# A change to a kernel

A Trainium2 kernel in Tile for eight cores. Each change is traced through the code before it is run; then its result is given, and at the end why.

## The inputs

From the reference program:

~~~python
D_MODEL = 1024
BATCH = 1
SEQ = 2048
DEPTH = 1
CHUNK = 64
A_LEFT_CHUNKS = 8
A_BAND = (A_LEFT_CHUNKS + 1) * CHUNK
HEAD_DIM = 64
MIX_WIDTH = D_MODEL
A_HEADS = 8
A_WIDTH = A_HEADS * HEAD_DIM
B_HEADS = 4
B_WIDTH = B_HEADS * 2 * HEAD_DIM
A_MAX_REL = 128
A_REL_SIZE = 2 * A_MAX_REL + 1
T5_BUCKETS = 32
T5_MAX_DIST = 128
D_FF = 2816
CONV_WIDTH = 3
Q_BLOCK = 128
RMS_EPS = 1e-6
IN_COLS = 3 * A_WIDTH + 3 * B_WIDTH
kernel_name = "hybrid_chunked_diff_convffn_trunk"
_drawn_inputs = setup_float32
def setup_float32(seed: int = 0) -> dict:
    key = jax.random.key(0)
    ks = jax.random.split(key, 20)
    f32 = jnp.float32
    nrm = lambda k, shape, scale: (jax.random.normal(k, shape, f32) * scale)
    return {
        "x": nrm(ks[0], (BATCH, SEQ, D_MODEL), 1.0),
        "attn_norm_g": 1.0 + nrm(ks[1], (DEPTH, D_MODEL), 0.02),
        "w_in": nrm(ks[2], (DEPTH, D_MODEL, IN_COLS), D_MODEL ** -0.5),
        "a_rel_bias": nrm(ks[3], (DEPTH, A_HEADS, A_REL_SIZE), 0.2),
        "t5_bias": nrm(ks[4], (T5_BUCKETS, 2 * B_HEADS), 0.2),
        "lambda_q1": nrm(ks[5], (DEPTH, HEAD_DIM), 0.1),
        "lambda_k1": nrm(ks[6], (DEPTH, HEAD_DIM), 0.1),
        "lambda_q2": nrm(ks[7], (DEPTH, HEAD_DIM), 0.1),
        "lambda_k2": nrm(ks[8], (DEPTH, HEAD_DIM), 0.1),
        "subln_g": 1.0 + nrm(ks[9], (DEPTH, 2 * HEAD_DIM), 0.02),
        "w_out": nrm(ks[10], (DEPTH, MIX_WIDTH, D_MODEL), MIX_WIDTH ** -0.5),
        "ffn_norm_g": 1.0 + nrm(ks[11], (DEPTH, D_MODEL), 0.02),
        "w_up": nrm(ks[12], (DEPTH, D_MODEL, 2 * D_FF), D_MODEL ** -0.5),
        "conv_w": nrm(ks[13], (DEPTH, CONV_WIDTH, 2 * D_FF), CONV_WIDTH ** -0.5),
        "conv_b": nrm(ks[14], (DEPTH, 2 * D_FF), 0.02),
        "w_down": nrm(ks[15], (DEPTH, D_FF, D_MODEL), D_FF ** -0.5),
        "final_norm_g": 1.0 + nrm(ks[16], (D_MODEL,), 0.02),
    }
def setup_float32(seed=0):
    import zlib
    import numpy as np
    out = dict(_drawn_inputs(seed))
    spreads = {}
    factors = {'a_rel_bias': 6.279,
     'lambda_q1': 8.0,
     'lambda_k2': 2.745,
     'subln_g': 4.618,
     'ffn_norm_g': 4.076,
     'conv_b': 4.297,
     'final_norm_g': 2.86}
    for name, (base, spread) in spreads.items():
        noise = np.random.default_rng([zlib.crc32(name.encode()), seed]).standard_normal(out[name].shape)
        drawn = base * np.exp(spread * noise) if base else spread * noise
        out[name] = __import__('jax').numpy.asarray(drawn.astype(out[name].dtype))
    for name, factor in factors.items():
        out[name] = (out[name] * factor).astype(out[name].dtype)
    return out
def setup_inputs():
    return {k: jnp.asarray(v).astype(jnp.bfloat16) for k, v in setup_float32(0).items()}
~~~

## The kernel

This version passes the check below.

~~~python
import numpy as np
import concourse.bass as bass
from concourse import mybir
from concourse.masks import make_identity
from contextlib import ExitStack
BF = mybir.dt.bfloat16
F32 = mybir.dt.float32
I32 = mybir.dt.int32
AF = mybir.ActivationFunctionType
OP = mybir.AluOpType
AX = mybir.AxisListType
CORES = ("core_a", "core_b", "hbm")
GROUPS = [list(range(8))]
S, D, DFF = 2048, 1024, 2816
NT = S // 128
EPS = 1e-6
STARTS = [(-90, 14), (-63, 13), (-45, 12), (-31, 11), (-22, 10), (-15, 9), (-11, 8), (-7, 7), (-6, 6), (-5, 5), (-4, 4), (-3, 3), (-2, 2), (-1, 1), (0, 0), (1, 17), (2, 18), (3, 19), (4, 20), (5, 21), (6, 22), (7, 23), (8, 24), (12, 25), (16, 26), (23, 27), (32, 28), (46, 29), (64, 30), (91, 31)]
N1 = 12
ND = 12
NORM2_MAX = 400.0
BIAS_MAX = 20.0
def t5_bucket_of_rel(rel):
    b = 15
    for lo, bb in STARTS:
        if rel >= lo:
            b = bb
    return b
def input_shard_spec():
    return {
        "a_rel_bias": (None, CORES, None),
        "t5_bias": (None, CORES),
    }
def kernel(tc, ins, outs):
    nc = tc.nc
    out = outs[0]
    x = ins["x"][0]
    pid = nc.partition_id()
    onehot_np = np.zeros((32, 384), np.float32)
    for j in range(383):
        onehot_np[t5_bucket_of_rel(127 - j), j] = 1.0
    onehot_np[15, 383] = 1.0
    onehot_d = nc.inline_tensor(onehot_np, name="t5_onehot")
    par_np = np.zeros((8, 2), np.float32)
    for c in range(8):
        par_np[c, c % 2] = 1.0
    par_d = nc.inline_tensor(par_np, name="parity")
    with ExitStack() as top:
        top.enter_context(tc.manual_schedule())
        const = top.enter_context(tc.sbuf_pool(name="const", bufs=1))
        wpool = top.enter_context(tc.sbuf_pool(name="wpool", bufs=1))
        dram = top.enter_context(tc.tile_pool(name="dram", bufs=1, space=bass.MemoryType.DRAM))
        wup1 = wpool.tile([128, 8, 2, N1 * 128], BF, name="wup1")
        wupv = ins["w_up"][0].rearrange("(k p) (h c) -> k p h c", p=128, h=2)
        ident = const.tile([128, 128], BF, name="ident")
        identf = const.tile([128, 128], F32, name="identf")
        ones_bf = const.tile([128, 128], BF, name="ones_bf")
        onesf = const.tile([1, 128], F32, name="onesf")
        eps_t = const.tile([128, 1], F32, name="eps_t")
        colv = const.tile([128, 2, 128], F32, name="colv")
        gat = const.tile([128, 8], F32, name="gat")
        gfin = const.tile([128, D], BF, name="gfin")
        neglam = const.tile([128, 1], F32, name="neglam")
        par = const.tile([128, 2], F32, name="par")
        x2T = const.tile([128, 8, 2, 130], BF, name="x2T")
        h2T = const.tile([128, 8, 2, 130], BF, name="h2T")
        mhalf = const.tile([128, 4], F32, name="mhalf")
        nc.vector.memset(mhalf[:], -0.5)
        zcol = const.tile([128, 1], F32, name="zcol")
        att = ExitStack()
        ap_ = att.enter_context(tc.sbuf_pool(name="ap", bufs=1))
        wout = ap_.tile([128, 8, D], BF, name="wout")
        xown = ap_.tile([128, 8, 2, 130], BF, name="xown")
        OT = [ap_.tile([128, 8, 2, 130], BF, name=f"OT{h}") for h in range(2)]
        Oin = [ap_.tile([128, 8, 2, 130], BF, name=f"Oin{h}", tag="Oin", bufs=1) for h in range(1)]
        qs = ExitStack()
        qp = qs.enter_context(tc.sbuf_pool(name="qp", bufs=1))
        QT = qp.tile([128, S], BF, name="QT")
        KT = qp.tile([128, 2, S], BF, name="KT")
        V = qp.tile([128, NT, 194], BF, name="V")
        Est = qp.tile([128, 2, 256], BF, name="Est")
        n4 = qp.tile([128, NT, 4], F32, name="n4")
        bchk = qp.tile([128, 1], F32, name="bchk")
        sc = [qp.tile([128, 1], F32, name=f"sc{g}") for g in range(4)]
        pr = ExitStack()
        xp = pr.enter_context(tc.sbuf_pool(name="xp", bufs=1, side="right"))
        pss = ExitStack()
        ps = pss.enter_context(tc.psum_pool(name="ps", bufs=1))
        xT = xp.tile([128, 8, 2064], BF, name="xT")
        win = xp.tile([128, 8, 448], BF, name="win")
        rstd = xp.tile([128, NT], F32, name="rstd")
        ss = xp.tile([128, NT], F32, name="ss")
        sv = xp.tile([128, 2, 128], BF, name="sv")
        sva = xp.tile([8, 128], BF, name="sva")
        rows = xp.tile([128, 2, 384], BF, name="rows")
        rows_d = dram.tile([2, 128, 384], BF, name="rows_d")
        wk = pr.enter_context(tc.sbuf_pool(name="wk", bufs=2, side="right"))
        oh = wk.tile([32, 384], F32, name="oh", bufs=1)
        nc.sync.dma_start(out=oh[:], in_=onehot_d[:])
        t5s = wk.tile([32, 1], BF, name="t5s", bufs=1)
        nc.sync.dma_start(out=t5s[:], in_=ins["t5_bias"][:, :])
        rel = wk.tile([128, 257], BF, name="rel", bufs=1)
        nc.sync.dma_start(out=rel[:], in_=ins["a_rel_bias"][0].to_broadcast([128, 257]))
        nc.scalar.preload_act_table_set("natural_log_exp_and_others")
        w3 = ins["w_in"][0].rearrange("(k p) (s c) -> p k s c", p=128, c=512)
        wv = win[:, :, 0:384].rearrange("p k (s h c) -> p k s h c", s=3, h=2)
        nc.scalar.dma_start(out=win[:, :, 320:448], in_=w3[:, :, 5, bass.ds((pid // 2) * 128, 128)])
        for s_ in range(3):
            nc.scalar.dma_start(out=wv[:, :, s_, 0, :], in_=w3[:, :, s_, bass.ds(pid * 64, 64)])
        for s_ in range(2):
            nc.scalar.dma_start(out=wv[:, :, s_, 1, :], in_=w3[:, :, 3 + s_, bass.ds(pid * 64, 64)])
        bounds = [0, 256, 512, 1024, 1536, 2048]
        for a_, b_ in zip(bounds, bounds[1:]):
            nc.sync.dma_start_transpose(xT[:, :, 16 + a_ : 16 + b_], x[a_:b_, :])
        nc.gpsimd.dma_start(out=sva[:], in_=ins["attn_norm_g"][0].rearrange("(t p) -> t p", p=128))
        make_identity(nc, ident[:])
        nc.vector.tensor_copy(identf[:], ident[:])
        nc.vector.memset(ones_bf[:], 1.0)
        nc.vector.memset(onesf[:], 1.0)
        nc.vector.memset(eps_t[:], EPS)
        nc.vector.memset(xT[:, :, 0:16], 0.0)
        nc.vector.memset(V[:, :, 0:1], 1.0)
        nc.vector.memset(V[:, :, 193:194], 1.0)
        nc.vector.memset(sv[:], 0.0)
        nc.vector.memset(OT[0][:, 0, :, 0:2], 0.0)
        nc.vector.memset(KT[64:128, 0, :], 0.0)
        nc.vector.memset(KT[0:64, 1, :], 0.0)
        nc.sync.dma_start(out=par[:], in_=par_d[bass.ds(pid, 1), :].to_broadcast([128, 2]))
        nc.sync.dma_start(out=sv[0:44, 0, :], in_=ins["conv_w"][0, 0].rearrange("(t p) -> t p", p=128))
        nc.sync.dma_start(out=sv[44:88, 0, :], in_=ins["conv_w"][0, 1].rearrange("(t p) -> t p", p=128))
        nc.sync.dma_start(out=sv[0:44, 1, :], in_=ins["conv_w"][0, 2].rearrange("(t p) -> t p", p=128))
        nc.sync.dma_start(out=sv[44:88, 1, :], in_=ins["conv_b"][0].rearrange("(t p) -> t p", p=128))
        nc.sync.dma_start(out=sv[96:104, 0, :], in_=ins["ffn_norm_g"][0].rearrange("(t p) -> t p", p=128))
        nc.sync.dma_start(out=sv[104:105, 0, :], in_=ins["subln_g"][0:1, :])
        lv = wk.tile([128, 4, 64], BF, name="lv", bufs=1)
        for i, nme in enumerate(("lambda_q1", "lambda_k1", "lambda_q2", "lambda_k2")):
            nc.sync.dma_start(out=lv[:, i, :], in_=ins[nme][0:1, :].to_broadcast([128, 64]))
        nc.sync.dma_start(out=wout[:], in_=ins["w_out"][0].rearrange("(k p) c -> p k c", p=128))
        nc.sync.dma_start(out=gfin[:], in_=ins["final_norm_g"][:].rearrange("(o n) -> o n", o=1).to_broadcast([128, D]))
        for k in range(8):
            nc.sync.dma_start(out=wup1[:, k], in_=wupv[k, :, :, 0 : N1 * 128])
        pga = ps.tile([128, 8], BF, name="pga", tag="w", bufs=5)
        nc.tensor.transpose(pga[:], sva[:], ident[0:8, 0:8])
        nc.vector.tensor_copy(gat[:], pga[:])
        def bias_strips():
            t5f = wk.tile([32, 128], F32, name="t5f", bufs=1)
            nc.vector.tensor_copy(t5f[:], t5s[:].to_broadcast([32, 128]))
            pw = ps.tile([128, 384], F32, name="pw", tag="w", bufs=5)
            nc.tensor.matmul(pw[:], lhsT=t5f[:], rhs=oh[:], start=True, stop=True)
            bd = wk.tile([128, 2, 384], F32, name="bd", bufs=1)
            far = wk.tile([128, 2], F32, name="far", bufs=1)
            nc.vector.tensor_copy(far[:, 0:1], rel[:, 256:257])
            nc.vector.tensor_copy(far[:, 1:2], pw[:, 383:384])
            nc.vector.memset(bd[:, 0, :], 0.0)
            nc.vector.tensor_scalar(bd[:, 0, 0:256], rel[:, 1:257], far[:, 0:1], None, op0=OP.subtract)
            nc.vector.tensor_scalar(bd[:, 1, :], pw[:], far[:, 1:2], None, op0=OP.subtract)
            bmx = wk.tile([128, 1], F32, name="bmx", bufs=1)
            bmn = wk.tile([128, 1], F32, name="bmn", bufs=1)
            bdf = bd[:].rearrange("p a b -> p (a b)")
            nc.vector.tensor_reduce(bmx[:], bdf, axis=AX.X, op=OP.max)
            nc.vector.tensor_reduce(bmn[:], bdf, axis=AX.X, op=OP.min)
            nc.vector.scalar_tensor_tensor(bchk[:], bmn[:], -1.0, bmx[:], op0=OP.mult, op1=OP.max)
            nc.vector.tensor_scalar(bchk[:], bchk[:], NORM2_MAX / BIAS_MAX, None, op0=OP.mult)
            nc.vector.tensor_scalar(bd[:], bd[:], BIAS_MAX, None, op0=OP.min)
            nc.scalar.activation(rows[:], bd[:], AF.Exp)
            nc.gpsimd.dma_start(out=rows_d[:].rearrange("a p b -> p a b"), in_=rows[:])
            for a in range(2):
                base = rows_d[a, :, 127:383]
                src = bass.AP(base.tensor, base.offset, [[383, 128], [1, 256]])
                nc.gpsimd.dma_start(out=Est[:, a, :], in_=src)
        def scale_win():
            for k in range(8):
                nc.vector.tensor_scalar(win[:, k, :], win[:, k, :], gat[:, k : k + 1], None, op0=OP.mult)
        def squares(p):
            xs = xT[:, :, 16 + p * 256 : 16 + (p + 1) * 256]
            xq = wk.tile([128, 8, 256], BF, name="xq", tag="xq", bufs=2)
            nc.scalar.activation(xq[:, 0:3, :], xs[:, 0:3, :], AF.Square)
            nc.vector.tensor_tensor(xq[:, 3:8, :], xs[:, 3:8, :], xs[:, 3:8, :], op=OP.mult)
            return xq
        def rms(p, xq):
            pr_ = ps.tile([128, 2], F32, name="pr", tag="w", bufs=5)
            for j in range(2):
                for k in range(8):
                    nc.tensor.matmul(
                        pr_[:, j : j + 1], lhsT=xq[:, k, j * 128 : (j + 1) * 128], rhs=ones_bf[:, 0:1],
                        start=j == 0 and k == 0, stop=k == 7, skip_group_check=True,
                    )
            sl = slice(p * 2, p * 2 + 2)
            nc.vector.tensor_scalar(ss[:, sl], pr_[:], 1.0 / D, EPS, op0=OP.mult, op1=OP.add)
            nc.gpsimd.tensor_tensor(rstd[:, sl], ss[:, sl], mhalf[:, 0:2], op=OP.pow)
        def proj_mm(t):
            pp = ps.tile([128, 448], F32, name="pp", tag="w", bufs=5)
            for k in range(8):
                nc.tensor.matmul(
                    pp[:], lhsT=xT[:, k, 16 + t * 128 : 16 + (t + 1) * 128], rhs=win[:, k, :],
                    start=k == 0, stop=k == 7,
                )
            qk = wk.tile([128, 256], BF, name="qk", tag="qk", bufs=3)
            nc.vector.tensor_scalar(qk[:], pp[:, 0:256], rstd[:, t : t + 1], None, op0=OP.mult)
            nc.scalar.activation(V[:, t, 1:193], pp[:, 256:448], AF.Copy, scale=rstd[:, t : t + 1])
            return qk
        def proj_tr(t, qk):
            pqk = ps.tile([128, 2, 128], BF, name="pqk", tag="w", bufs=5)
            for h in range(2):
                nc.tensor.transpose(pqk[:, h, :], qk[:, h * 128 : (h + 1) * 128], ident[:])
            cs = slice(t * 128, (t + 1) * 128)
            nc.vector.tensor_copy(QT[:, cs], pqk[:, 0, :])
            nc.vector.tensor_copy(KT[0:64, 0, cs], pqk[0:64, 1, :])
            nc.scalar.copy(KT[64:128, 1, cs], pqk[64:128, 1, :])
            qq = wk.tile([128, 256], F32, name="qq", tag="qq", bufs=2)
            nc.gpsimd.tensor_tensor(qq[:], qk[:], qk[:], op=OP.mult)
            return qq
        def norms(t, qq):
            nc.vector.reduce_sum(n4[:, t, :], qq[:].rearrange("p (a b) -> p a b", a=4), axis=AX.X)
        def guard(g):
            mx = wk.tile([128, 1], F32, name="mx", tag="mx", bufs=2)
            m1 = wk.tile([1, 1], F32, name="m1", tag="m1", bufs=2)
            def a():
                nc.vector.tensor_reduce(
                    mx[:], n4[:, 0 : 4 * g + 4, :].rearrange("p a b -> p (a b)"), axis=AX.X, op=OP.max
                )
                nc.vector.tensor_tensor(mx[:], mx[:], bchk[:], op=OP.max)
            def b():
                pm = ps.tile([1, 128], F32, name="pm", tag="w", bufs=5)
                nc.tensor.matmul(pm[:], lhsT=mx[:], rhs=identf[:], start=True, stop=True)
                nc.vector.tensor_reduce(m1[:], pm[:], axis=AX.X, op=OP.max)
                nc.vector.tensor_scalar(m1[:], m1[:], NORM2_MAX, 0.125, op0=OP.is_le, op1=OP.mult)
            def c():
                pm = ps.tile([128, 1], F32, name="pm2", tag="w", bufs=5)
                nc.tensor.matmul(pm[:], lhsT=onesf[:], rhs=m1[:], start=True, stop=True)
                nc.vector.tensor_copy(sc[g][:], pm[:])
            return a, b, c
        pps = qs.enter_context(tc.sbuf_pool(name="pps", bufs=8))
        def attention(g):
            acc = {}
            strips = [("A", kt, max(kt, 4 * g), min(kt + 4, 4 * g + 3)) for kt in range(max(0, 4 * g - 4), 4 * g + 4)]
            near = []
            for s_ in strips:
                near.append(s_)
                near.append(("B", s_[1], max(s_[1], 4 * g), 4 * g + 3))
            far = [("B", kt, 4 * g, 4 * g + 3) for kt in range(4 * g - 4)]
            diag, near = near[-8:], near[:-8]
            wide = far + near
            strips = []
            while diag or wide:
                if wide:
                    strips.append(wide.pop(0))
                if diag:
                    strips.append(diag.pop(0))
            last = {}
            for which, kt, t0, t1 in strips:
                for t in range(t0, t1 + 1):
                    last[which, t] = kt
            started = set()
            live = {}
            def score(n):
                which, kt, t0, t1 = strips[n]
                nq = (t1 - t0 + 1) * 128
                a = 0 if which == "A" else 1
                st = ps.tile([128, 512], F32, name="st", tag="w", bufs=5)
                nc.tensor.matmul(
                    st[:, :nq], lhsT=KT[:, a, kt * 128 : (kt + 1) * 128],
                    rhs=QT[:, t0 * 128 : (t1 + 1) * 128], start=True, stop=True,
                )
                pt = pps.tile([128, 512], BF, name="ptile", tag="ptile")
                nc.scalar.activation(pt[:, :nq], st[:, :nq], AF.Exp, scale=sc[g][:])
                e0, e1 = max(t0, kt), min(t1, kt + 1)
                if e0 <= e1:
                    cs = slice((e0 - t0) * 128, (e1 - t0 + 1) * 128)
                    es = slice((e0 - kt) * 128, (e1 - kt + 1) * 128)
                    nc.vector.tensor_tensor(pt[:, cs], pt[:, cs], Est[:, a, es], op=OP.mult)
                if which == "A" and t1 == kt + 4:
                    c0 = (t1 - t0) * 128 + 64
                    nc.gpsimd.memset(pt[0:64, c0 : c0 + 64], 0.0)
                live[n] = pt
            def value(n):
                if not acc:
                    acc["A"] = ps.tile([128, 4, 65], F32, name="accA", tag="accA", bufs=1)
                    for i in range(2):
                        acc[i] = ps.tile([128, 2, 129], F32, name=f"accB{i}", tag=f"accB{i}", bufs=1)
                which, kt, t0, t1 = strips[n]
                pt = live.pop(n)
                for t in range(t0, t1 + 1):
                    blk = pt[:, (t - t0) * 128 : (t - t0 + 1) * 128]
                    i = t - 4 * g
                    if which == "A":
                        bank, dst, rhs = "A", acc["A"][:, i, :], V[:, kt, 0:65]
                    else:
                        bank, dst, rhs = i // 2, acc[i // 2][:, i % 2, :], V[:, kt, 65:194]
                    nc.tensor.matmul(
                        dst, lhsT=blk, rhs=rhs, start=bank not in started, stop=kt == last[which, t], skip_group_check=True
                    )
                    started.add(bank)
            ons = []
            def normalise():
                rb_ = pps.tile([128, 4, 1], F32, name="rcb", tag="rcb", bufs=2)
                r0 = pps.tile([128, 4, 1], F32, name="rc0", tag="rc0", bufs=2)
                ra = pps.tile([128, 4, 2], F32, name="rca", tag="rca", bufs=2)
                On = pps.tile([128, 4, 256], BF, name="On", tag="On", bufs=2)
                for b in range(2):
                    nc.vector.reciprocal(rb_[:, 2 * b : 2 * b + 2, :], acc[b][:, :, 128:129])
                nc.vector.reciprocal(r0[:], acc["A"][:, :, 0:1])
                for b in range(2):
                    nc.vector.tensor_tensor(
                        On[:, 2 * b : 2 * b + 2, 128:256], acc[b][:, :, 0:128],
                        rb_[:, 2 * b : 2 * b + 2, :].to_broadcast([128, 2, 128]), op=OP.mult,
                    )
                nc.vector.tensor_tensor(
                    ra[:], r0[:].to_broadcast([128, 4, 2]), par[:].unsqueeze(1).to_broadcast([128, 4, 2]), op=OP.mult
                )
                for q in range(2):
                    nc.vector.tensor_tensor(
                        On[:, :, q * 64 : (q + 1) * 64], acc["A"][:, :, 1:65],
                        ra[:, :, q : q + 1].to_broadcast([128, 4, 64]), op=OP.mult,
                    )
                ons.append(On)
            fin = [lambda: finish_tiles(ons[0][:, 0:2], 4 * g), lambda: finish_tiles(ons[0][:, 2:4], 4 * g + 2)]
            return [(lambda n=n: score(n), lambda n=n: value(n)) for n in range(len(strips))], normalise, fin
        def finish_tiles(On, t0):
            h, s0 = t0 // 8, t0 % 8
            pO = ps.tile([128, 2, 2, 128], BF, name="pO", tag="w", bufs=5)
            for j in range(2):
                for a in range(2):
                    nc.tensor.transpose(pO[:, j, a, :], On[:, j, a * 128 : (a + 1) * 128], ident[:])
            nc.vector.tensor_copy(OT[h][:, s0, :, 2:130], pO[:, 0])
            nc.scalar.copy(OT[h][:, s0 + 1, :, 2:130], pO[:, 1])
            for j in range(2):
                s1, h1 = s0 + 1 + j, h
                if s1 == 8:
                    s1, h1 = 0, h + 1
                if h1 < 2:
                    nc.gpsimd.tensor_copy(OT[h1][:, s1, :, 0:2], OT[h][:, s0 + j, :, 128:130])
        def send(h):
            oin = Oin[0] if h == 0 else ap_.tile([128, 8, 2, 130], BF, name="Oin1", tag="Oin", bufs=1)
            with tc.collective(replica_groups=GROUPS, shared_outs=[oin[:]], sems=1) as cc:
                inc = cc.remote_dma_broadcast_einops(
                    oin[:].rearrange("p r a q -> p r (a q)"), OT[h][:].rearrange("p r a q -> p r (a q)"),
                    remote_sem=cc.sems[0], rearrange="R p S f -> S p R f",
                )
                cc.wait_inc(cc.sems[0], inc, acquire=[oin[:]])
            return oin
        def mix_units(h, oin, mp, ps, wtag, wbufs):
            mixT = mp.tile([128, 8, 130], BF, name="mixT", tag="mixT")
            ov = oin[:].rearrange("p (q two) a c -> p q two a c", two=2)
            diff = mp.tile([128, 4, 130], F32, name="diff", tag="diff")
            sq = mp.tile([128, 4, 130], BF, name="sq", tag="sq")
            rs = mp.tile([128, 4, 130], F32, name="rs", tag="rs")
            sq2 = mp.tile([128, 8, 130], BF, name="sq2", tag="sq2")
            r2 = mp.tile([128, 130], F32, name="r2", tag="r2")
            def u0():
                nc.vector.scalar_tensor_tensor(
                    diff[:], ov[:, :, 1, 1, :], neglam[:], ov[:, :, 0, 1, :], op0=OP.mult, op1=OP.add
                )
                nc.scalar.activation(sq[:], diff[:], AF.Square)
                nc.vector.tensor_tensor(mixT[:, 0:4, :], ov[:, :, 0, 0, :], ov[:, :, 1, 0, :], op=OP.add)
            def u1(q):
                pS = ps.tile([128, 260], F32, name="pS", tag=wtag, bufs=wbufs)
                nc.tensor.matmul(
                    pS[:], lhsT=ones_bf[:], rhs=sq[:, 2 * q : 2 * q + 2, :].rearrange("p a b -> p (a b)"), start=True, stop=True
                )
                rq = rs[:, 2 * q : 2 * q + 2, :].rearrange("p a b -> p (a b)")
                nc.scalar.activation(rq, pS[:], AF.Ln, scale=1.0 / 128, bias=eps_t[:])
                nc.scalar.activation(rq, rq, AF.Exp, scale=-0.5)
                nc.vector.tensor_tensor(
                    mixT[:, 4 + 2 * q : 6 + 2 * q, :], diff[:, 2 * q : 2 * q + 2, :], rs[:, 2 * q : 2 * q + 2, :], op=OP.mult
                )
            def u2(m0):
                m1 = min(8, m0 + 3)
                px = ps.tile([128, 3, 130], F32, name="px", tag=wtag, bufs=wbufs)
                for m in range(m0, m1):
                    for k in range(8):
                        nc.tensor.matmul(
                            px[:, m - m0, :], lhsT=wout[:, k, m * 128 : (m + 1) * 128], rhs=mixT[:, k, :],
                            start=m == m0 and k == 0, stop=k == 7, skip_group_check=True,
                        )
                nc.vector.tensor_tensor(x2T[:, m0:m1, h, :], px[:, : m1 - m0, :], xown[:, m0:m1, h, :], op=OP.add)
                nc.scalar.activation(sq2[:, m0:m1, :], x2T[:, m0:m1, h, :], AF.Square)
            def u3():
                pst = ps.tile([128, 130], F32, name="pst", tag=wtag, bufs=wbufs)
                for m in range(8):
                    nc.tensor.matmul(pst[:], lhsT=ones_bf[:], rhs=sq2[:, m, :], start=m == 0, stop=m == 7)
                nc.scalar.activation(r2[:], pst[:], AF.Ln, scale=1.0 / D, bias=eps_t[:])
                nc.scalar.activation(r2[:], r2[:], AF.Exp, scale=-0.5)
            def u4():
                for m in range(8):
                    nc.vector.scalar_tensor_tensor(
                        h2T[:, m, h, :], x2T[:, m, h, :], colv[:, 0, 96 + m : 97 + m], r2[:], op0=OP.mult, op1=OP.mult
                    )
            return [u0, lambda: u1(0), lambda: u1(1), lambda: u2(0), lambda: u2(3), lambda: u2(6), u3, u4]
        def small_consts():
            for j in range(2):
                pt = ps.tile([128, 128], BF, name="ptv", tag="w", bufs=5)
                nc.tensor.transpose(pt[:], sv[:, j, :], ident[:])
                nc.vector.tensor_copy(colv[:, j, :], pt[:])
            lp = wk.tile([128, 2, 64], F32, name="lp", bufs=1)
            nc.vector.tensor_tensor(lp[:, 0, :], lv[:, 0, :], lv[:, 1, :], op=OP.mult)
            nc.vector.tensor_tensor(lp[:, 1, :], lv[:, 2, :], lv[:, 3, :], op=OP.mult)
            ls = wk.tile([128, 2], F32, name="ls", bufs=1)
            nc.vector.reduce_sum(ls[:], lp[:], axis=AX.X)
            le = wk.tile([128, 2], F32, name="le", bufs=1)
            nc.scalar.activation(le[:], ls[:], AF.Exp)
            nc.vector.tensor_scalar(neglam[:], le[:, 1:2], le[:, 0:1], -0.2, op0=OP.subtract, op1=OP.add)
        def scale_wout():
            nc.vector.tensor_scalar(
                wout[:, 4:8, :], wout[:, 4:8, :], colv[:, 0, 104:105], 0.8, op0=OP.mult, op1=OP.mult
            )
        def run(pairs, fill, ahead=3):
            n, done = len(pairs), 0
            for i in range(min(ahead, n)):
                pairs[i][0]()
            for i in range(n):
                if i + ahead < n:
                    pairs[i + ahead][0]()
                pairs[i][1]()
                upto = (i + 1) * len(fill) // n
                while done < upto:
                    fill[done]()
                    done += 1
        qks, qqs, xqs = {}, {}, {}
        def P(t):
            qks[t] = proj_mm(t)
        def T(t):
            qqs[t] = proj_tr(t, qks.pop(t))
        def N(t):
            norms(t, qqs.pop(t))
        def Q(p):
            xqs[p] = squares(p)
        def R(p):
            rms(p, xqs.pop(p))
        bias_strips()
        Q(0)
        scale_win()
        R(0)
        P(0)
        Q(1)
        P(1)
        T(0)
        R(1)
        P(2)
        T(1)
        N(0)
        P(3)
        T(2)
        N(1)
        Q(2)
        Q(3)
        R(2)
        P(4)
        T(3)
        N(2)
        R(3)
        N(3)
        ga, gb, gc = guard(0)
        ga()
        P(5)
        gb()
        T(4)
        gc()
        for a in range(2):
            nc.vector.memset(Est[64:128, a, 0:64], 0.0)
        N(4)
        p0, norm0, fin0 = attention(0)
        run(p0, [lambda: P(6), lambda: T(5), lambda: (Q(4), N(5)), lambda: P(7), lambda: (T(6), R(4))])
        norm0()
        P(8)
        N(6)
        T(7)
        N(7)
        ga, gb, gc = guard(1)
        ga()
        P(9)
        gb()
        fin0[0]()
        fin0[1]()
        gc()
        Q(5)
        T(8)
        R(5)
        p1, norm1, fin1 = attention(1)
        g2, g3 = guard(2), guard(3)
        run(p1, [
            lambda: P(10), lambda: (T(9), Q(6)), lambda: (N(8), N(9)),
            lambda: P(11), lambda: (T(10), R(6)), lambda: (N(10), Q(7)),
            lambda: P(12), lambda: (T(11), R(7)), lambda: N(11),
            lambda: P(13), lambda: (T(12), g2[0]()), lambda: N(12), lambda: (T(13), g2[1]()),
            lambda: (N(13), g2[2]()),
        ])
        p2, norm2, fin2 = attention(2)
        p3, norm3, fin3 = attention(3)
        norm1()
        P(14)
        for i in range(3):
            p2[i][0]()
        fin1[0]()
        fin1[1]()
        oin0 = send(0)
        P(15)
        T(14)
        for h in range(2):
            nc.gpsimd.tensor_copy(xown[:, :, h, :], xT[:, :, bass.ds(pid * 128 + (h * 1024 + 14), 130)])
        mu = mix_units(0, oin0, ap_, ps, "w", 5)
        fill = [lambda: N(14), lambda: T(15), small_consts, lambda: N(15), g3[0], g3[1], g3[2], scale_wout, mu[0], mu[1], mu[2]]
        run([(lambda: None, v) if i < 3 else (s_, v) for i, (s_, v) in enumerate(p2)], fill)
        for i in range(3):
            p3[i][0]()
        norm2()
        mu[3]()
        mu[4]()
        fin2[0]()
        fin2[1]()
        run([(lambda: None, v) if i < 3 else (s_, v) for i, (s_, v) in enumerate(p3)], mu[5:])
        norm3()
        for f in fin3:
            f()
        oin1 = send(1)
        pr.close()
        w2p = top.enter_context(tc.sbuf_pool(name="w2p", bufs=1, side="right"))
        wup2 = w2p.tile([128, 8, 2, (22 - N1) * 128], BF, name="wup2")
        for k in range(8):
            nc.sync.dma_start(out=wup2[:, k], in_=wupv[k, :, :, N1 * 128 :])
        pss.close()
        qs.close()
        ff = top.enter_context(ExitStack())
        fp = ff.enter_context(tc.sbuf_pool(name="fp", bufs=1, side="right"))
        ps = ff.enter_context(tc.psum_pool(name="psf", bufs=1, reuse_waits="tile"))
        def residual(j, tag):
            po = [ps.tile([128, 512], F32, name=f"po{j}{h}", tag=tag, bufs=2) for h in range(2)]
            for h in range(2):
                for m in range(4):
                    nc.tensor.matmul(
                        po[h][:, m * 128 : (m + 1) * 128], lhsT=x2T[:, h * 4 + m, j, 2:130],
                        rhs=ident[:], start=m == 0, stop=False, skip_group_check=True,
                    )
            return po
        def up(js, i):
            wsrc, il = (wup1, i) if i < N1 else (wup2, i - N1)
            n = len(js)
            pus, t0s, t1s, t2s = [], [], [], []
            for half in range(2):
                pu = ps.tile([128, 2, 130], F32, name="pu", tag="pu", bufs=4)
                for k in range(8):
                    nc.tensor.matmul(
                        pu[:, 0:n, :], lhsT=wsrc[:, k, half, il * 128 : (il + 1) * 128],
                        rhs=h2T[:, k, js[0] : js[0] + n, :], start=k == 0, stop=k == 7,
                    )
                pus.append(pu)
            shape = [128, n, 128]
            for half in range(2):
                c = i + 22 * half
                t0 = fp.tile(shape, F32, name="t0", tag=f"t0{n}", bufs=4 - n)
                nc.scalar.activation(
                    t0[:], pus[half][:, 0:n, 2:130], AF.Identity, scale=colv[:, 1, c : c + 1], bias=colv[:, 1, 44 + c : 45 + c]
                )
                t0s.append(t0)
            for half in range(2):
                c = i + 22 * half
                t1 = fp.tile(shape, F32, name="t1", tag=f"t1{n}", bufs=4 - n)
                nc.vector.scalar_tensor_tensor(
                    t1[:], pus[half][:, 0:n, 1:129], colv[:, 0, 44 + c : 45 + c], t0s[half][:], op0=OP.mult, op1=OP.add
                )
                t1s.append(t1)
            for half in range(2):
                c = i + 22 * half
                t2 = fp.tile(shape, F32, name="t2", tag=f"t2{n}", bufs=2 * ND if n == 1 else 4)
                nc.vector.scalar_tensor_tensor(
                    t2[:], pus[half][:, 0:n, 0:128], colv[:, 0, c : c + 1], t1s[half][:], op0=OP.mult, op1=OP.add
                )
                t2s.append(t2)
            return t2s
        def gate(uv, n, eng):
            sg = fp.tile([128, n, 128], F32, name="sg", tag=f"sg{n}", bufs=4 - n)
            nc.scalar.activation(sg[:], uv[0][:], AF.Silu)
            a = fp.tile([128, n, 128], BF, name="actT", tag=f"actT{n}", bufs=2 * ND if n == 1 else 22 - ND)
            eng.tensor_tensor(a[:], sg[:], uv[1][:], op=OP.mult)
            return a
        def down(po, i, a, j):
            for h in range(2):
                nc.tensor.matmul(
                    po[h][:], lhsT=a[:, j, :], rhs=wd[:, i, h * 512 : (h + 1) * 512],
                    start=False, stop=False, skip_group_check=True,
                )
        def final(j, po):
            ssf = fp.tile([128, 2], F32, name="ssf", tag="ssf", bufs=2)
            for h in range(2):
                jk = fp.tile([128, 512], BF, name="jk", tag="jk", bufs=2)
                nc.scalar.activation(jk[:], po[h][:], AF.Square, scale=1.0 / 32, accum_out=ssf[:, h : h + 1])
            st_ = fp.tile([128, 1], F32, name="st_", tag="st_", bufs=2)
            nc.vector.tensor_tensor(st_[:], ssf[:, 0:1], ssf[:, 1:2], op=OP.add)
            rf = fp.tile([128, 1], F32, name="rf", tag="rf", bufs=2)
            nc.gpsimd.tensor_scalar(rf[:], st_[:], EPS, None, op0=OP.add)
            nc.gpsimd.tensor_tensor(rf[:], rf[:], mhalf[:, 0:1], op=OP.pow)
            y = fp.tile([128, D], BF, name="y", tag="y", bufs=2)
            for h in range(2):
                nc.vector.scalar_tensor_tensor(
                    y[:, h * 512 : (h + 1) * 512], po[h][:], rf[:], gfin[:, h * 512 : (h + 1) * 512], op0=OP.mult, op1=OP.mult
                )
            return y
        def ship(j, y):
            with tc.collective(replica_groups=GROUPS, shared_outs=[recv[:]], sems=1) as cc:
                inc = cc.remote_dma_broadcast_einops(recv[:], y[:], remote_sem=cc.sems[0], repeat="R p f -> S p R f")
                cc.wait_inc(cc.sems[0], inc, acquire=[recv[:]])
            ov = out[0][j * 1024 : (j + 1) * 1024, :].rearrange("(r p) c -> p r c", p=128)
            for q in range(2):
                nc.sync.dma_start(out=ov[:, 4 * q : 4 * q + 4, :], in_=recv[:, 4 * q : 4 * q + 4, :])
        mu = mix_units(1, oin1, ap_, ps, "pj", 2)
        uvs = []
        for i in range(ND):
            uvs.append(up([0], i))
            if i >= ND - len(mu):
                mu[i - (ND - len(mu))]()
        att.close()
        wdp = ff.enter_context(tc.sbuf_pool(name="wdp", bufs=1))
        wd = wdp.tile([128, 22, D], BF, name="wd")
        for a, b in ((0, 4), (4, 8), (8, 13), (13, 18), (18, 22)):
            nc.sync.dma_start(
                out=wd[:, a:b, :], in_=ins["w_down"][0][a * 128 : b * 128, :].rearrange("(k p) c -> p k c", p=128)
            )
        recv = wdp.tile([128, 8, D], BF, name="recv")
        acts0, acts1 = {}, {}
        prev = None
        for i in range(ND, 22):
            uv = up([0, 1], i)
            for _ in range(2):
                if len(acts0) < ND:
                    j = len(acts0)
                    acts0[j] = gate(uvs[j], 1, nc.gpsimd)
            if prev is not None:
                acts1[i - 1] = gate(prev, 2, nc.gpsimd)
            prev = uv
        acts1[21] = gate(prev, 2, nc.gpsimd)
        po0 = residual(0, "po")
        po1 = residual(1, "pj")
        def down0(i):
            if i < ND:
                down(po0, i, acts0[i], 0)
            else:
                down(po0, i, acts1[i], 0)
        def down1(i):
            down(po1, i, acts1[i], 0 if i < ND else 1)
        d0 = list(range(22))
        d1 = list(range(ND, 22)) + list(range(ND))
        prev = None
        for i in range(ND):
            uv = up([1], i)
            if prev is not None:
                acts1[i - 1] = gate(prev, 1, nc.gpsimd if i < 8 else nc.vector)
            prev = uv
            if d0:
                for j in d0[:3]:
                    down0(j)
                d0 = d0[3:]
                if not d0:
                    y0 = final(0, po0)
                    ship(0, y0)
            else:
                for j in d1[:2]:
                    down1(j)
                d1 = d1[2:]
        acts1[ND - 1] = gate(prev, 1, nc.vector)
        for j in d1:
            down1(j)
        y1 = final(1, po1)
        ship(1, y1)
~~~

## The check

Each version is built for the chip and then run in the instruction-level simulator with its race detector on. The run must end, and the outputs must be finite and agree with the reference within bounds. A version can fail by a data race, a semaphore race, a deadlock, NaN or inf, wrong values, a read of memory that it has not written, or a refusal by the build. The simulator fills memory that was never written with NaN and refuses most reads of bytes that still belong to an earlier tile. Tile gives a tile its slot at its first write; tiles of one tag take their slots in the order in which the code first writes them, while other ready work may be reordered; a deadlock over slots is found when the kernel is built.

## Change 1, to the kernel above

~~~diff
--- before.py
+++ after.py
@@ -8,6 +8,7 @@
 I32 = mybir.dt.int32
 AF = mybir.ActivationFunctionType
 OP = mybir.AluOpType
+ET = mybir.EngineType
 AX = mybir.AxisListType
 CORES = ("core_a", "core_b", "hbm")
 GROUPS = [list(range(8))]
@@ -81,6 +82,7 @@
         n4 = qp.tile([128, NT, 4], F32, name="n4")
         bchk = qp.tile([128, 1], F32, name="bchk")
         sc = [qp.tile([128, 1], F32, name=f"sc{g}") for g in range(4)]
+        flag = [qp.tile([1, 1], I32, name=f"flag{h}") for h in range(2)]
         pr = ExitStack()
         xp = pr.enter_context(tc.sbuf_pool(name="xp", bufs=1, side="right"))
         pss = ExitStack()
@@ -93,6 +95,7 @@
         sva = xp.tile([8, 128], BF, name="sva")
         rows = xp.tile([128, 2, 384], BF, name="rows")
         rows_d = dram.tile([2, 128, 384], BF, name="rows_d")
+        badd_d = dram.tile([2, 128, 384], F32, name="badd_d")
         wk = pr.enter_context(tc.sbuf_pool(name="wk", bufs=2, side="right"))
         oh = wk.tile([32, 384], F32, name="oh", bufs=1)
         nc.sync.dma_start(out=oh[:], in_=onehot_d[:])
@@ -160,8 +163,10 @@
             nc.vector.tensor_reduce(bmn[:], bdf, axis=AX.X, op=OP.min)
             nc.vector.scalar_tensor_tensor(bchk[:], bmn[:], -1.0, bmx[:], op0=OP.mult, op1=OP.max)
             nc.vector.tensor_scalar(bchk[:], bchk[:], NORM2_MAX / BIAS_MAX, None, op0=OP.mult)
-            nc.vector.tensor_scalar(bd[:], bd[:], BIAS_MAX, None, op0=OP.min)
-            nc.scalar.activation(rows[:], bd[:], AF.Exp)
+            nc.sync.dma_start(out=badd_d[:].rearrange("a p b -> p a b"), in_=bd[:])
+            bdc = wk.tile([128, 2, 384], F32, name="bdc", bufs=1)
+            nc.vector.tensor_scalar(bdc[:], bd[:], BIAS_MAX, None, op0=OP.min)
+            nc.scalar.activation(rows[:], bdc[:], AF.Exp)
             nc.gpsimd.dma_start(out=rows_d[:].rearrange("a p b -> p a b"), in_=rows[:])
             for a in range(2):
                 base = rows_d[a, :, 127:383]
@@ -224,6 +229,8 @@
                 nc.tensor.matmul(pm[:], lhsT=mx[:], rhs=identf[:], start=True, stop=True)
                 nc.vector.tensor_reduce(m1[:], pm[:], axis=AX.X, op=OP.max)
                 nc.vector.tensor_scalar(m1[:], m1[:], NORM2_MAX, 0.125, op0=OP.is_le, op1=OP.mult)
+                if g % 2:
+                    nc.vector.tensor_scalar(flag[g // 2][:], m1[:], 0.0625, None, op0=OP.is_lt)
             def c():
                 pm = ps.tile([128, 1], F32, name="pm2", tag="w", bufs=5)
                 nc.tensor.matmul(pm[:], lhsT=onesf[:], rhs=m1[:], start=True, stop=True)
@@ -329,6 +336,83 @@
                     s1, h1 = 0, h + 1
                 if h1 < 2:
                     nc.gpsimd.tensor_copy(OT[h1][:, s1, :, 0:2], OT[h][:, s0 + j, :, 128:130])
+        def guarded(h):
+            unsafe = nc.values_load(
+                flag[h][0:1, 0:1], engines=[ET.PE, ET.Activation, ET.DVE, ET.Pool, ET.SP], min_val=0, max_val=1
+            )
+            with tc.If(unsafe > 0):
+                badd = pps.tile([128, 2, 256], F32, name="badd", tag="badd", bufs=1)
+                for a in range(2):
+                    base = badd_d[a, :, 127:383]
+                    nc.sync.dma_start(
+                        out=badd[:, a, :], in_=bass.AP(base.tensor, base.offset, [[383, 128], [1, 256]])
+                    )
+                    nc.vector.tensor_scalar(badd[:, a, :], badd[:, a, :], 8.0, None, op0=OP.mult)
+                    nc.vector.memset(badd[64:128, a, 0:64], -1e30)
+                edge = pps.tile([128, 128], F32, name="edge", tag="edge", bufs=1)
+                nc.vector.memset(edge[:], 0.0)
+                nc.vector.memset(edge[0:64, 64:128], -1e30)
+                for t in range(8 * h, 8 * h + 8):
+                    if t % 2 == 0:
+                        On = pps.tile([128, 4, 256], BF, name="On", tag="On", bufs=2)
+                    for a in range(2):
+                        first = max(0, t - 4) if a == 0 else 0
+                        chunks = [(k0, min(k0 + 4, t + 1)) for k0 in range(first, t + 1, 4)]
+                        def scores(k0, k1):
+                            st = ps.tile([128, 512], F32, name="sg_", tag="w", bufs=5)
+                            extra = [(kt, badd[:, a, (t - kt) * 128 : (t - kt + 1) * 128]) for kt in range(k0, k1) if t - kt < 2]
+                            if a == 0 and k0 <= t - 4 < k1:
+                                extra.append((t - 4, edge[:]))
+                            nc.tensor.matmul(
+                                st[:, : (k1 - k0) * 128], lhsT=QT[:, t * 128 : (t + 1) * 128],
+                                rhs=KT[:, a, k0 * 128 : k1 * 128], start=True, stop=not extra, skip_group_check=True,
+                            )
+                            for kt, b in extra:
+                                nc.tensor.matmul(
+                                    st[:, (kt - k0) * 128 : (kt - k0 + 1) * 128], lhsT=b, rhs=identf[:],
+                                    start=False, stop=True, skip_group_check=True,
+                                )
+                            return st
+                        mc = pps.tile([128, 4], F32, name="mc", tag="mc", bufs=2)
+                        nm = pps.tile([128, 1], F32, name="nm", tag="nm", bufs=2)
+                        for c, (k0, k1) in enumerate(chunks):
+                            st = scores(k0, k1)
+                            nc.vector.tensor_reduce(mc[:, c : c + 1], st[:, : (k1 - k0) * 128], axis=AX.X, op=OP.max)
+                        nc.vector.tensor_reduce(nm[:], mc[:, 0 : len(chunks)], axis=AX.X, op=OP.max)
+                        nc.vector.tensor_scalar(nm[:], nm[:], -0.125, None, op0=OP.mult)
+                        acc = ps.tile([128, 129], F32, name="accg", tag="accA" if a == 0 else "accB0", bufs=1)
+                        width = 65 if a == 0 else 129
+                        v0 = 0 if a == 0 else 65
+                        for k0, k1 in chunks:
+                            n = (k1 - k0) * 128
+                            st = scores(k0, k1)
+                            pt = pps.tile([128, 512], BF, name="pg", tag="ptile")
+                            nc.scalar.activation(pt[:, :n], st[:, :n], AF.Exp, scale=0.125, bias=nm[:])
+                            pT = ps.tile([128, 512], BF, name="pTg", tag="w", bufs=5)
+                            for j in range(k1 - k0):
+                                nc.tensor.transpose(
+                                    pT[:, j * 128 : (j + 1) * 128], pt[:, j * 128 : (j + 1) * 128], ident[:]
+                                )
+                            pq = pps.tile([128, 512], BF, name="pqg", tag="ptile")
+                            nc.vector.tensor_copy(pq[:, :n], pT[:, :n])
+                            for j in range(k1 - k0):
+                                nc.tensor.matmul(
+                                    acc[:, :width], lhsT=pq[:, j * 128 : (j + 1) * 128], rhs=V[:, k0 + j, v0 : v0 + width],
+                                    start=k0 + j == first, stop=k0 + j == t,
+                                )
+                        rg = pps.tile([128, 1], F32, name="rg", tag="nm", bufs=2)
+                        if a == 0:
+                            nc.vector.reciprocal(rg[:], acc[:, 0:1])
+                            for q in range(2):
+                                nc.vector.tensor_scalar(
+                                    On[:, t % 2, q * 64 : (q + 1) * 64], acc[:, 1:65], rg[:], par[:, q : q + 1],
+                                    op0=OP.mult, op1=OP.mult,
+                                )
+                        else:
+                            nc.vector.reciprocal(rg[:], acc[:, 128:129])
+                            nc.vector.tensor_scalar(On[:, t % 2, 128:256], acc[:, 0:128], rg[:], None, op0=OP.mult)
+                    if t % 2 == 1:
+                        finish_tiles(On, t - 1)
         def send(h):
             oin = Oin[0] if h == 0 else ap_.tile([128, 8, 2, 130], BF, name="Oin1", tag="Oin", bufs=1)
             with tc.collective(replica_groups=GROUPS, shared_outs=[oin[:]], sems=1) as cc:
@@ -492,6 +576,7 @@
             p2[i][0]()
         fin1[0]()
         fin1[1]()
+        guarded(0)
         oin0 = send(0)
         P(15)
         T(14)
@@ -511,6 +596,7 @@
         norm3()
         for f in fin3:
             f()
+        guarded(1)
         oin1 = send(1)
         pr.close()
         w2p = top.enter_context(tc.sbuf_pool(name="w2p", bufs=1, side="right"))
~~~

### Trace

1. Hunks in order.
 - `ET` alias.
 - `flag`: two [1,1] I32 tiles in `qp`.
 - `badd_d`: an F32 DRAM tile [2,128,384].
 - `bias_strips`: DMA of `bd` to `badd_d`; the clamp now writes a new tile `bdc`, which Exp reads.
 - `guard.b`: for odd g, `flag[g // 2]` is written from `m1`.
 - `guarded(h)`: a register load on five engines, then a `tc.If` that recomputes eight query tiles. It uses new `pps` tags badd, edge, mc, nm, existing tags ptile and On, and PSUM tags w, accA, accB0.
 - Calls: `guarded(0)` before `send(0)`, `guarded(1)` before `send(1)`.

2. `bd` and `bdc`. `nc.sync.dma_start(out=badd_d[:]..., in_=bd[:])` reads `bd` after both halves are written: columns 256:384 of half 0 by the memset, the rest by the two subtracts. The clamp formerly overwrote `bd`. Does the DMA now race with it? No: it writes `bdc`, and nothing writes `bd` again. Exp reads `bdc`, complete at [128,2,384], so `rows` holds the old values.

3. SP order. The DMA sits on SP behind the `xT` transposes and weight loads and waits for DVE's `bd`. Nothing feeding `bd` is issued later on SP: `oh`, `t5s` and `rel` are issued first. The transposes share one stream, and the new DMA does not transpose. No cycle.

4. Flag value. `m1` is 0.125 when the maximum is at most 400, otherwise 0. `is_lt` against 0.0625 gives 0 when safe and 1 when unsafe; converted to I32 this is 0 or 1, inside `min_val=0, max_val=1`. g=1 writes `flag[0]` over n4 tiles 0..7; g=3 writes `flag[1]` over 0..15. `guard(1)`'s gb precedes `guarded(0)`; `g3[1]`, in the fill of p2, precedes `guarded(1)`. Each flag has a writer before its read. Tile orders the DVE write before the five loads, which matters because the Trainium skill's Vector engine page says same-engine program order alone does not make a read-after-write safe.

5. Is the branch taken with these inputs? q and k are rms-normalised rows times a matrix of variance 1/1024, so a 64-wide squared norm averages about 64; 400 lies far out. The A bias has deviation 0.2 × 6.279 = 1.26; a difference against the far entry has about 1.78, so an extreme near 8 gives `bchk` near 8 × 20 = 160. Both are under 400. The t5 deviation is only 0.2. The flag is expected to be 0 and the body skipped; the build must still accept it.

6. Engines in the body: PE matmuls and transposes, ACT Exp and a copy in `finish_tiles`, DVE, Pool copies of halo columns, SP DMAs. All five are in `engines=[...]`. Pool touches only SBUF `OT`, so the rule that GpSimd cannot reach PSUM holds.

7. Slot counts in `guarded(0)`. Before it, `p2[0..2][0]()` write three ptile tiles whose last readers are the values after the If. Of 8 slots, 5 remain. Each chunk uses two, `pg` and `pqg`, each finished within the chunk. Trips at t=0: one chunk for A, one for B. t=4 A: first=0, chunks (0,4),(4,5). t=7 B: (0,4),(4,8). Would the sixth new ptile need a slot held by a live p2 tile? Under strict rotation it would, and its release lies after the If. Tile takes slots from a free pool, so a released `pg` slot serves. The printed lines do not show more; this remains the one slot risk.

8. Other tags. `On`: norm0's and norm1's tiles are finished by fin0 and fin1; four per call rotate through two slots. `accA` and `accB0`: the g=1 accumulators are last read in `norm1()`, and g=2's are first written by `value` after the If. For `guarded(1)` `norm3()` and fin3 have run. `w`: st of p2 are consumed by their Exps; the body holds at most one score and one transpose tile. `nm` and `rg` share two slots: `nm` is last read by Exp, before `rg`. mc needs at most 4 columns: t=15 B has (0,4),(4,8),(8,12),(12,16), exactly 4.

9. PSUM and operands. Score group: the first matmul covers (k1−k0)×128 ≤ 512 fp32, one bank, with start; the bias matmuls add with start=False, as the skill's PSUM page requires for an open group. `lhsT=b, rhs=identf` gives out[query,key] = b[key,query], matching `badd` with key on partitions. Both operands are F32. bf16 transposes write BF tiles of matching dtype. `acc[:, :129]` fits a bank. DVE ops take one PSUM tensor at a time; scalars `rg` and `par` are both F32 as two pointer scalars require.

10. Indices. `badd` reads offset 127 + 383p + j, greatest 127 + 48641 + 255 = 49023 < 49152. The -1e30 block matches `Est[64:128, a, 0:64]`; `edge` matches the zeroed `pt[0:64]` upper half at kt = t−4. Scaling by 8 undoes the 0.125. t−kt is 0 or 1 for biased blocks, columns up to 256. QT, KT and V for tiles 0..7 are written before `guarded(0)`; 8..15 before `guarded(1)`, T(15) being in p2's fill.

11. OT rewrite. `finish_tiles(On, t - 1)` rewrites `OT[h]` and halo columns after fin1 or fin3, before the send. For h=0, t−1=6 also writes `OT[1][:, 0, :, 0:2]`, which fin2 never overwrites, so ordering holds. With the branch skipped, OT keeps the fast path's values.

12. Space per partition, 32-byte rounding. wpool 49152; const 13120; ap 42944; qp with flags 20000; pps 12480 + 2048 + 512 + 64 + 64 = 15168; xp 42624; wk with `bdc` 21856. Sum 204864 against about 212,800, leaving about 8,000 bytes. After `pr.close()`, `wup2` at 40960 replaces the right side's 64480. It fits.

13. Names and scope. `pps` is bound before the first call; `ps` is the first pool at both calls and is rebound later. `scores` is called in the same iteration, so its `a` and `t` are current. The pools stay open past `guarded(1)`.

14. Control flow and collectives. Cores can branch differently, but the sends lie outside the If, so each core reaches both. Before If(0), no engine waits on `send(0)`. Between the Ifs SP has no work that depends on later instructions. No cross-engine cycle appears.

15. Weighing. No certain fault was found. The riskiest new access is the ptile allocation inside `guarded(0)` with three live p2 tiles, closed by the free-pool slot rule with 5 free against 2 needed. Next is building an If under manual scheduling, whose internals are not printed. With the flag expected at 0, outputs match the passing kernel. The forecast is a pass; failing that, a deadlock over slots or a build refusal.

Verdict before the run: it passes the check (chance of passing: 75 in 100).

### Result

The version deadlocked.

~~~text
concourse.bass_interp.DeadlockException: Deadlock detected!
Tile pg_1083 (needed by I-1059, BassTileConditionalBlock from kernel.py::343) is waiting for a slot of tag 'ptile' of pool 'pps' (bufs=8); only 3 of that tag's slots are held (by ptile_1016, ptile_1020, ptile_1025), but this control-flow block can't start until as many are free as its body uses.
If the tiles on a line above must be live at the same time, raise bufs= for their tag or give some of them another tag.
Core 0, ins I-1687, InstRemoteDMABroadcastHostgenTriggerAnt from kernel.py::418 deadlocked waiting for instruction I-1059, BassTileConditionalBlock from kernel.py::343 to start in instruction I-1687
Core 0, ins I-1688, InstRegisterAlu from kernel.py::418 deadlocked waiting for instruction I-1687, InstRemoteDMABroadcastHostgenTriggerAnt from kernel.py::418 to start in instruction I-1688
Core 0, ins I-1689, InstRemoteDMABroadcastHostgenTriggerAnt from kernel.py::419 deadlocked waiting for instruction I-1177, InstTensorCopy from kernel.py::338 to complete in instruction I-1689
Core 0, ins I-1689, InstRemoteDMABroadcastHostgenTriggerAnt from kernel.py::419 deadlocked waiting for instruction I-1174, InstTensorCopy from kernel.py::331 to complete in instruction I-1689
Core 0, ins I-1689, InstRemoteDMABroadcastHostgenTriggerAnt from kernel.py::419 deadlocked waiting for instruction I-1303, InstTensorCopy from kernel.py::332 to complete in instruction I-1689
Core 0, ins I-1689, InstRemoteDMABroadcastHostgenTriggerAnt from kernel.py::419 deadlocked waiting for instruction I-1687, InstRemoteDMABroadcastHostgenTriggerAnt from kernel.py::418 to complete in instruction I-1689
Core 0, ins I-1689, InstRemoteDMABroadcastHostgenTriggerAnt from kernel.py::419 deadlocked waiting for instruction I-1684, InstTensorCopy from kernel.py::338 to complete in instruction I-1689
[cut]
~~~

## Trying a fix

The message says the conditional block waits for slots of tag `ptile`: of `bufs=8`, 3 are held, 5 free, fewer than its body uses. The holders are the `pt` tiles that `p2[0..2][0]()` writes; their last readers are the `value` calls in the later `run`, after the block in program order. The body names 24 chunks times `pg` and `pqg`, 48 tiles, so its demand is likely capped at all 8. Step 7 counted 2 live at once. Adding `guarded(0)` after those scores set this off; the waits at the send follow from the unstarted block. A repair must leave no `ptile` held across the block. Moving the three scores after `guarded(0)` does so without SBUF, unlike another tag. `guarded(1)` follows `run` of p3, with none held.

~~~diff
--- before.py
+++ after.py
@@ -573,9 +573,9 @@
         norm1()
         P(14)
-        for i in range(3):
-            p2[i][0]()
         fin1[0]()
         fin1[1]()
         guarded(0)
+        for i in range(3):
+            p2[i][0]()
         oin0 = send(0)
         P(15)
~~~

Every g=1 `ptile` is consumed before `norm1`, so all 8 slots can be free when the block starts, whatever it demands up to 8. The accumulators, both `On` tiles and the `w` tiles before it also have their last readers ahead of it. Scores of p2 still precede their values, and no space is added. The remaining risk is a second fault hidden so far, in the untaken body or around the collective; a pass is more likely. Chance of passing: 77 in 100.

The patched version passed the check.

The run confirms that the block starts once the three early scores stand behind it, and that outputs agree; it does not show the exact slot count demanded, which "likely capped at all 8" guessed: 5 free were too few and 8 were enough, so the demand lies between 6 and 8. Nor does it show a chip run, or the values the body computes, since the flag is expected to be 0. The patch cures the fault for the check and gives up issuing those scores before `fin1`. "A repair must leave no `ptile` held" is too strong: separate tags for `pg` and `pqg` would be another place to mend.

## Why change 1 failed

The deciding rule is the message's own: a control-flow block starts only when each tag has as many free slots as its body uses. That use is not the count of tiles the body writes: 48 pass through `ptile`, and the patched version starts with its 8 slots. Under manual scheduling, as in this kernel, a slot held at entry by a tile whose last reader stands behind the block can never be given back in time. Before the change no block stood between `score` and `value`, so the early scores of p2 only used slots that the later values freed.

On a chip. The build stops while the instructions are being ordered, so no program exists and nothing reaches a chip.

The trace in hindsight. Step 7 found the right place and closed it wrongly. "Tile takes slots from a free pool, so a released `pg` slot serves" is about reuse inside the body and overlooks that the block needs its slots before it starts. Step 15 repeated this as "5 free against 2 needed". Step 7 sampled a few trips and never totalled the body's `ptile` tiles.

The printed code showed the conflict: three live tiles, `bufs=8`, a body that sends all its `pg` and `pqg` tiles through that tag, and `value(n)` behind the block. Step 14's "No cross-engine cycle appears" looked at engines and not at slots.

Step 12's sum recounts to 204864 bytes and stands. The patched version leaves the body as it was and changes only what is live at its entry.

To carry over. When a Tile `If` is inserted between a tile's first write and its last read, compare the slots left free in each tag with the slots the body uses, because the block must have them before it starts. Where the body sends more tiles through a tag than `bufs`, the safe plan is to have all of that tag's slots free at entry. Either move the first write behind the block or the last read ahead of it, or give the body tags of its own.
